# A change to a kernel

A Trainium2 kernel in Tile. Each change is traced through the code before it is run; then its result is given, and at the end why.

## The inputs

From the reference program:

~~~python
D_MODEL = 1024
BATCH = 1
SEQ = 256
DEPTH = 1
DEC_BATCH = 1
DEC_SEQ = 1024
PAST_LEN = 128
N_GROUPS = 4
D_POOL = D_MODEL
D_CONV = D_MODEL
D_FNET = D_MODEL
G_POOL = D_POOL // N_GROUPS
G_FNET = D_FNET // N_GROUPS
POOL_WINDOWS = (2, 4, 8, 16)
CONV_WIDTH = 31
CONV_PAD = CONV_WIDTH // 2
D_FF = 4 * D_MODEL
D_PLE = 256
N_BRANCH = 3
D_IN = D_POOL + 2 * D_CONV + D_FNET + N_BRANCH * D_MODEL
SPLITS = (D_POOL, D_POOL + 2 * D_CONV, D_POOL + 2 * D_CONV + D_FNET)
EPS = 1e-6
kernel_name = "hybrid_pool_conv_fourier_encoder"
_first_inputs = setup_inputs
_narrow_inputs = setup_inputs
~~~

The reference program's inputs, by name, type and shape:

~~~text
x_prompt: float32 [1, 256, 1024]
x_sample: float32 [1, 1024, 1024]
p_prompt: float32 [1, 1, 256, 256]
p_sample: float32 [1, 1, 1024, 256]
norm_mix_g: float32 [1, 1024]
w_in: float32 [1, 1024, 7168]
b_gate: float32 [1, 3072]
pool_w: float32 [1, 4, 256, 256]
pool_scale: float32 [1, 1024]
conv_w: float32 [1, 31, 1024]
conv_b: float32 [1, 1024]
conv_ln_g: float32 [1, 1024]
conv_ln_b: float32 [1, 1024]
conv_out_w: float32 [1, 1024, 1024]
fnet_w: float32 [1, 4, 256, 256]
w_o: float32 [1, 1024, 1024]
norm_ff_g: float32 [1, 1024]
w_ff1: float32 [1, 1024, 4096]
w_ff2: float32 [1, 4096, 1024]
norm_ple_g: float32 [1, 1024]
w_ple_gate: float32 [1, 1024, 1024]
w_ple_proj: float32 [1, 256, 1024]
final_norm_g: float32 [1024]
~~~

## The kernel

This version passes the check below. Parts that the changes do not touch are left out, as marked.

~~~python
from collections import deque
import numpy as np
import concourse.bass as bass
import concourse.tile as tile
from concourse import mybir
F32 = mybir.dt.float32
F32R = mybir.dt.float32r
AF = mybir.ActivationFunctionType
ALU = mybir.AluOpType
P = 128
KT = 8
S = 1024
R = 256
T = S + R
SLOT = 1288
WIDE = 1328
GAP = 15
TAPS = 31
CW = S + GAP + R
NB = ((0, 512), (512, 512), (1024, 256))
EW, OW = 642, 638
EPS = 1e-6
V_GMIX, V_GFF, V_GPLE, V_GFIN, V_BG, V_PS, V_CB, V_LG, V_LB, V_CWT = 0, 8, 16, 24, 32, 56, 64, 72, 80, 88
NV = V_CWT + KT * TAPS
NEDGE = 4 * 40
NCONST = NV + P + 10 + 1 + 4 + NEDGE
class Weights:
    def __init__(self, nc, pool, units):
        self.nc, self.pool, self.units = nc, pool, units
        self.raw, self.split = {}, {}
        self.loaded = self.prepared = self.at = 0
    def load(self, upto, parts=1):
        todo = []
        while self.loaded < min(upto, len(self.units)):
            i = self.loaded
            if self.units[i][1] is not None:
                self.raw[i] = self.pool.tile([P, 1024], F32, tag="wr", bufs=2, name=f"wr{i}")
# ... lines 38 to 46 left out
    def load_into(self, tiles):
        for t in tiles:
            self.nc.sync.dma_start(out=t[:, :1024], in_=self.units[self.loaded][1])
            self.raw[self.loaded] = t[:, :1024]
            self.loaded += 1
    def prepare_parts(self, parts):
        raw = self.raw.pop(self.prepared)
        hi, lo = self.operands()
        for c in range(0, 1024, 1024 // parts):
            cols = slice(c, c + 1024 // parts)
            self.nc.vector.tensor_copy(out=hi[:, cols], in_=raw[:, cols])
            self.nc.vector.tensor_tensor(out=lo[:, cols], in0=raw[:, cols], in1=hi[:, cols].bitcast(F32),
                                         op=ALU.subtract)
            yield
    def operands(self):
        i = self.prepared
        self.prepared += 1
        self.split[i] = tuple(self.pool.tile([P, 1024], F32R, tag=t, bufs=3, name=f"{t}{i}") for t in ("wh", "wl"))
        return self.split[i]
    def prepare(self, upto):
        nc = self.nc
        while self.prepared < min(upto, len(self.units)):
# ... lines 69 to 77 left out
            (nc.gpsimd if eng in "pq" else nc.vector).tensor_tensor(
                out=lo, in0=raw, in1=hi[:, :].bitcast(F32), op=ALU.subtract)
    def next(self, ahead=2, loads=3):
        i = self.at
        self.at += 1
        self.prepare(i + 1 + ahead)
        self.load(i + loads + ahead)
        return self.split.pop(i)
def trunk_tile(tc, nc, a):
    from contextlib import ExitStack
    with ExitStack() as ctx:
        _trunk(ctx, tc, nc, a)
def _trunk(ctx, tc, nc, a):
    cp = ctx.enter_context(tc.tile_pool(name="const", bufs=1))
    wp = ctx.enter_context(tc.tile_pool(name="wts", bufs=2))
    bp = ctx.enter_context(tc.tile_pool(name="big", bufs=1))
    dp = ctx.enter_context(tc.tile_pool(name="spill", bufs=1, space=bass.MemoryType.DRAM))
    pm = ctx.enter_context(tc.tile_pool(name="pm", bufs=2, space=bass.MemoryType.PSUM))
    pq = ctx.enter_context(tc.tile_pool(name="pq", bufs=2, space=bass.MemoryType.PSUM))
    ctx.enter_context(tc.manual_schedule(engines={mybir.EngineType.SP}))
    dve, act, pe, pool, sp = nc.vector, nc.scalar, nc.tensor, nc.gpsimd, nc.sync
    BUFS = dict(R=16, F=8, v=2, c=2, q=2, s=3)
    count = [0]
    def slot(tag, dt=F32, name="x"):
        count[0] += 1
        cols = WIDE if tag in "vc" else SLOT
        return bp.tile([P, cols], dt, tag=tag, bufs=BUFS[tag], name=f"{name}{count[0]}")
    def spill(cols, name):
        count[0] += 1
        return dp.tile([P, cols], F32, tag=f"{name}{count[0]}", name=f"d_{name}{count[0]}")
    def mm_psum():
        count[0] += 1
        return pm.tile([P, 1536], F32, tag="mm", name=f"mm{count[0]}")
    def sm_psum():
        count[0] += 1
        return pq.tile([P, 512], F32, tag="sm", name=f"sm{count[0]}")
    def f32(ap):
        return ap.bitcast(F32)
    cst = cp.tile([P, NCONST], F32, name="cst")
# ... lines 117 to 123 left out
    last_scale = cst[:, o:o + 4].rearrange("p (i s) -> p i s", i=2)
    o += 4
    edge = cst[:, o:o + NEDGE]
    mean_col = cp.tile([P, 1], F32, name="mean_col")
    dve.memset(mean_col, 1.0 / 1024.0)
    def vec(base, i):
        return cst[:, base + i:base + i + 1]
    bg = deque()
    def pump(budget):
        while bg and budget > 0:
            try:
                budget -= next(bg[0])
            except StopIteration:
                bg.popleft()
    def drain():
        pump(1e9)
    def passes(ps, w, x, wc, xo, blocks, first, last, between=None):
        (wh, wl), (xh, xl) = w, x
        for n, (ww, xx) in enumerate(((wh, xh), (wh, xl), (wl, xh))):
            for po, xb, size in blocks:
                ins = pe.matmul(ps[:, po:po + size], ww[:, wc:wc + P], xx[:, xo + xb:xo + xb + size],
                                start=first and n == 0, stop=last and n == 2)
                if between:
                    next(between, None)
        return ins
    TB = tuple((b, b, n) for b, n in NB)
    def mtile(ps, w, xs, wcs, blocks=TB, xo=0, first=True, last=True):
        for j, (x, wc) in enumerate(zip(xs, wcs)):
            passes(ps, w, x, wc, xo, blocks, first and j == 0, last and j == len(xs) - 1)
    def split(src, tag, name, cols=T, lo_tag=None, eng=dve):
        hi = slot(tag, dt=F32R, name=name + "h")
        lo = slot(lo_tag or tag, dt=F32R, name=name + "l")
        act.activation(out=hi[:, :cols], in_=src[:, :cols], func=AF.Copy)
        eng.tensor_tensor(out=lo[:, :cols], in0=src[:, :cols], in1=f32(hi[:, :cols]), op=ALU.subtract)
        return hi, lo
    def token_rsqrt(ss, lo=0, hi=T):
        n = (hi - lo) // P
        pc = sm_psum()
        for _ in token_sums(pc, ss, lo, hi):
            pass
        return rsqrt_of(pc, n)
    def token_sums(pc, ss, lo=0, hi=T):
        for j in range((hi - lo) // P):
            pe.matmul(pc[:, j:j + 1], ss[:, lo + j * P:lo + (j + 1) * P], ones_col, start=True, stop=True)
            yield
    def rsqrt_of(pc, n):
        count[0] += 1
        c = cp.tile([P, 10], F32, tag="cmp", bufs=2, name=f"cmp{count[0]}")
        r = cp.tile([P, 10], F32, tag="cmr", bufs=2, name=f"cmr{count[0]}")
        dve.tensor_scalar(out=c[:, :n], in0=pc[:, :n], scalar1=1.0 / 1024.0, scalar2=EPS,
                          op0=ALU.mult, op1=ALU.add)
        pool.tensor_tensor(out=r[:, :n], in0=c[:, :n], in1=mhalf[:, :n], op=ALU.pow)
        return r
    def token_rows(r, dst, lo=0, hi=T, by_dma=True):
        n = (hi - lo) // P
        if by_dma:
# ... lines 180 to 182 left out
            rt = cp.tile([10, P], F32, tag="cmt", bufs=1, name=f"cmt{count[0]}")
            act.activation(out=rt[:n, :], in_=ps[:n, :P], func=AF.Copy)
            d = dp.tile([1, T], F32, tag=f"rt{count[0]}", name=f"d_rt{count[0]}")
# ... lines 186 to 195 left out
    def token_stat(ss, dst, by_dma=True):
        token_rows(token_rsqrt(ss), dst, by_dma=by_dma)
    def stat_steps(ss, dst, k0, k1):
        r = []
        return {k0: lambda: r.append(token_rsqrt(ss)), k1: lambda: token_rows(r[0], dst)}
# ... lines 201 to 222 left out
    def row_tile(name):
        count[0] += 1
        return cp.tile([P, T], F32, tag="rb", bufs=1, name=f"{name}_{count[0]}")
    W = Weights(nc, wp, units)
    K8 = [k * P for k in range(KT)]
    def pool_raw(b, tag):
        t = slot(tag, name="wpr")
        sp.dma_start(out=t[:, :1024], in_=a["w_pool"][b])
        return t
    PARTS = (slice(0, 512), slice(512, T)), (slice(0, T),)
# ... lines 233 to 243 left out
    F = []
# ... lines 245 to 253 left out
    ph, mw_t, mw_d, X = [], [], [], []
    ss = slot("c", name="ss")
    def square(k):
        if k == 0:
            act.activation(out=ss[:, :T], in_=F[k][:, :T], func=AF.Square)
        else:
            sq = slot("v", name="sq")
            if k == 1:
                pool.tensor_tensor(out=sq[:, :T], in0=F[k][:, :T], in1=F[k][:, :T], op=ALU.mult)
            else:
                act.activation(out=sq[:, :T], in_=F[k][:, :T], func=AF.Square)
            dve.tensor_tensor(out=ss[:, :T], in0=ss[:, :T], in1=sq[:, :T], op=ALU.add)
    def proj(ps, w, i, k, between=None):
        passes(ps, w, ph[k], k * 512 + (i % 4) * P, 0, TB, k == 0, k == 1, between)
    prj = {}
    def proj_out(i, ps):
        st = slot("R" if i < 5 else "s", name="prj")
        act.activation(out=st[:, :T], in_=ps[:, :T], func=AF.Copy)
        prj[i] = st
    def proj_spill(i):
        sp.dma_start(out=proj_d[:, i * T:(i + 1) * T], in_=prj.pop(i)[:, :T])
# ... lines 275 to 287 left out
    def channel_map_out(g, pm_, ps_):
        t = slot("cv"[g % 2], dt=F32R, name="mw")
        for src, h, l, n in ((pm_[:, :512], t[:, :512], t[:, 512:1024], 512),
                             (ps_[:4], mid[0][:4, g * 256:(g + 1) * 256], mid[1][:4, g * 256:(g + 1) * 256], 256)):
            act.activation(out=h, in_=src, func=AF.Copy)
            dve.tensor_tensor(out=l, in0=src, in1=f32(h), op=ALU.subtract)
        mw_t.append(t)
    def xn_scale(k):
        dve.scalar_tensor_tensor(out=F[k][:, :T], in0=F[k][:, :T], scalar=vec(V_GMIX, k), in1=rb,
                                 op0=ALU.mult, op1=ALU.mult)
    def pool_slots():
        return slot("R", dt=F32R, name="wph"), slot("R", dt=F32R, name="wpl")
    def pool_split(raw, hi, lo):
        dve.tensor_copy(out=hi[:, :1024], in_=raw[:, :1024])
        dve.tensor_tensor(out=lo[:, :1024], in0=raw[:, :1024], in1=f32(hi[:, :1024]), op=ALU.subtract)
    first_u = []
    def fold_step(g, h, eng=act):
        w, m = W.next(0, 1), wp[g // 2]
        ps = mm_psum()
# ... lines 307 to 332 left out
    def map_step(g, w):
        return g, *channel_map(g, w, sm_psum(), sm_psum()[:, :256])
    xnh = []
    def xn_hi(k):
        hi = slot("R", dt=F32R, name="xnh")
        xnh.append(hi)
        return act.activation(out=hi[:, :T], in_=F[k][:, :T], func=AF.Copy)
    def xn_lo(k, eng=dve):
        lo = slot("R", dt=F32R, name="xnl")
        ins = eng.tensor_tensor(out=lo[:, :T], in0=F[k][:, :T], in1=f32(xnh[k][:, :T]), op=ALU.subtract)
        X.append((xnh[k], lo))
        return ins
    E = mybir.EngineType
    with tc.manual_schedule(engines={E.PE, E.DVE, E.Activation, E.Pool}):
# ... lines 347 to 354 left out
        for _ in steps:
            pass
        ct = slot("R", dt=F32R, name="ct")
# ... lines 358 to 361 left out
        pss = [mm_psum(), mm_psum()]
        for k, blocks, inner in ((0, TB[:1], 1), (0, TB[1:], 1), (1, TB, 0)):
# ... lines 364 to 367 left out
            for j, n in order:
                ww, xx = ((wh, xh), (wl, xh), (wh, xl))[j]
                wc = k * 512 + n * P
                for po, xb, size in blocks:
                    pe.matmul(pss[n][:, po:po + size], ww[:, wc:wc + P], xx[:, xb:xb + size],
                              start=k == 0 and j == 0, stop=k == 1 and j == 2)
        square(0)
        square(1)
        proj_out(0, pss[0])
        square(2)
        pool.dma_start(out=ct[:, :1156], in_=a["dft"][4][:, :1156])
        proj_out(1, pss[1])
        square(3)
        W.load_into(raws)
        def proj_tile(i):
            ps = mm_psum()
            proj(ps, w, i, 0)
            proj(ps, w, i, 1)
            return ps
# ... lines 387 to 389 left out
        proj_out(3, proj_tile(3))
        w = W.next(0, 0)
        ps = proj_tile(4)
        square(6)
# ... lines 394 to 404 left out
        ps = mm_psum()
# ... lines 406 to 408 left out
        ps = mm_psum()
# ... lines 410 to 420 left out
        mid = [slot("q", dt=F32R, name="mid") for _ in range(2)]
        wf = W.next(0, 1)
        channel_map_out(*map_step(0, wf))
        fold_step(0, 0)
# ... lines 425 to 432 left out
        xn_scale(0)
        wf = W.next(0, 1)
        channel_map_out(*map_step(2, wf))
        xn_hi(0)
# ... lines 437 to 465 left out
        xn_scale(6)
        xn_lo(5, pool)
        xn_hi(6)
        xn_lo(6)
# ... lines 470 to 472 left out
        for t in mw_t:
            mw_d.append(spill(1024, "mw"))
            sp.dma_start(out=mw_d[-1], in_=f32(t[:, :1024]))
        wu = [W.next(0, 3), W.next(0, 3)]
        pss_u = [mm_psum(), mm_psum()]
        for k in range(10):
            for n in range(2):
                j = k - 2 * n
                if 0 <= j < KT:
                    passes(pss_u[n], wu[n], X[j], K8[j], 0, TB, j == 0, j == KT - 1)
    msp_d = dp.tile([16, 1024], F32, tag="msp", name="d_msp")
    for n, t in enumerate((mid[0], mid[1], mid[0], mid[0])):
        act.dma_start(out=msp_d[4 * n:4 * n + 4, :], in_=f32(t[:4, :1024]))
    def fold(k):
        x = F[k]
        t = slot("s", name="fold")
        act.activation(out=t[:, 0:513:512], in_=x[:, 0:513:512], func=AF.Copy)
        dve.tensor_tensor(out=t[:, 1:512], in0=x[:, 1:512], in1=x[:, 1023:512:-1], op=ALU.add)
        yield .62
        dve.tensor_tensor(out=t[:, 513:1024], in0=x[:, 1:512], in1=x[:, 1023:512:-1], op=ALU.subtract)
        yield .62
        dve.tensor_tensor(out=x[:, 513:640], in0=x[:, 1025:1152], in1=x[:, 1279:1152:-1], op=ALU.add)
        dve.tensor_tensor(out=x[:, 642:769], in0=x[:, 1025:1152], in1=x[:, 1279:1152:-1], op=ALU.subtract)
        act.activation(out=x[:, 512:642:129], in_=x[:, 1024:1153:128], func=AF.Copy)
        act.activation(out=x[:, 640:641], in_=t[:, 256:257], func=AF.Copy)
        yield .4
        dve.tensor_tensor(out=x[:, 0:256], in0=t[:, 0:256], in1=t[:, 512:256:-1], op=ALU.add)
        dve.tensor_tensor(out=x[:, 256:512], in0=t[:, 0:256], in1=t[:, 512:256:-1], op=ALU.subtract)
        yield .67
        dve.tensor_tensor(out=x[:, 769:1024], in0=t[:, 513:768], in1=t[:, 1023:768:-1], op=ALU.subtract)
        dve.tensor_tensor(out=x[:, 1024:1280], in0=t[:, 513:769], in1=t[:, 1023:767:-1], op=ALU.add)
        yield .67
    pooled_d = [None] * 8
    def pooled(i, u):
        win = 1 + i // 2
        e = edge[:, (win - 1) * 40:win * 40]
        s, lo, hi = u, 0, 1304
        bufs = [slot("c", name="w1"), slot("c", name="w2")]
# ... lines 511 to 521 left out
        for c0, c1, e0 in ((8, 16, 0), (1024, 1048, 8), (1288, 1296, 32)):
            dve.tensor_tensor(out=s[:, c0:c1], in0=s[:, c0:c1], in1=e[:, e0:e0 + c1 - c0], op=ALU.mult)
        r = bufs[win % 2]
        for c0, n, o0 in ((8, S, 0), (1040, R, S)):
            dve.scalar_tensor_tensor(out=r[:, o0:o0 + n], in0=s[:, c0:c0 + n], scalar=1.0 / (1 << win),
                                     in1=u[:, c0:c0 + n], op0=ALU.mult, op1=ALU.subtract)
        pooled_d[i] = spill(T, "pl")
        act.dma_start(out=pooled_d[i], in_=r[:, :T])
        yield 1.8
    def pair(xs, blocks=TB, between=()):
        between = dict(between)
        ws = [W.next(), W.next(1)]
        pss = [mm_psum(), mm_psum()]
        for k in range(len(xs) + 2):
            for n in range(2):
                j = k - 2 * n
                if 0 <= j < len(xs):
                    ins = passes(pss[n], ws[n], xs[j], K8[j], 0, blocks, j == 0, j == len(xs) - 1)
            if k in between:
                with tc.issue_after(ins.ins):
                    between[k]()
        return pss
    inside = {}
    def single():
        w = W.next()
        ps = mm_psum()
        for j in range(KT):
            ins = passes(ps, w, X[j], K8[j], 0, TB, j == 0, j == KT - 1)
            if j in inside:
                with tc.issue_after(ins.ins):
                    inside.pop(j)()
        return ps
    def up_evac(i, ps):
        u = slot("v", name="up")
        for c0, c1 in ((0, 8), (1032, 1040), (1296, 1304)):
            pool.memset(u[:, c0:c1], 0.0)
        act.activation(out=u[:, 8:1032], in_=ps[:, :S], func=AF.Copy)
        act.activation(out=u[:, 1040:1296], in_=ps[:, S:T], func=AF.Copy)
        return u
    gate_d = []
    def gate(i):
        ps = single()
        st = slot("s", name="gt")
        act.activation(out=st[:, :T], in_=ps[:, :T], func=AF.Sigmoid, bias=vec(V_BG, i))
        d = spill(T, "gate")
        act.dma_start(out=d, in_=st[:, :T])
        gate_d.append(d)
    Z = []
    def zsplit(k):
        Z.append(split(F[k], "svcqFFFF"[k], "z", lo_tag="svcqFFFs"[k]))
        yield 1.4
    def fold_weights(g):
        p, m = slot("s", name="wf"), slot("s", name="wf")
        act.dma_start(out=p[:, :1024], in_=w_in[16 + 2 * g])
        act.dma_start(out=m[:, :1024], in_=w_in[17 + 2 * g])
        t = row_tile("wf")
        dve.tensor_tensor(out=t[:, :1024], in0=p[:, :1024], in1=m[:, :1024], op=ALU.add)
        yield 1.14
        dve.tensor_tensor(out=m[:, :1024], in0=p[:, :1024], in1=m[:, :1024], op=ALU.subtract)
        act.dma_start(out=folded[g], in_=t[:, :1024])
        act.dma_start(out=folded[4 + g], in_=m[:, :1024])
        yield 1.14
    fold_q = [fold(k) for k in range(KT)]
    for i, ps in enumerate(pss_u):
        bg.append(pooled(7 - i, up_evac(i, ps)))
        bg.append(fold_q.pop(0))
    with tc.issue_after(last[0].ins), tc.issue_after(last[1].ins):
        pump(12)
    for i in range(2, 8):
        ps = single()
        u = up_evac(i, ps)
        bg.append(pooled(7 - i, u))
        bg.append(fold_q.pop(0))
        if i < 6:
            bg.append(fold_weights(i - 2))
        with tc.issue_after(last[0].ins), tc.issue_after(last[1].ins):
            pump(13)
    bg.extend(zsplit(k) for k in range(KT - 1))
    for i in range(2):
        gate(i)
        pump(13)
    bg.append(zsplit(KT - 1))
    drain()
    EB = ((0, 0, 322), (512, 322, 320))
    OB = ((0, 0, 320), (512, 320, 318))
    u_d = {}
    def u_evac(key, ps, blocks, cols):
        st = slot("F", dt=F32R, name="u")
        for po, xo, n in blocks:
            act.activation(out=st[:, xo:xo + n], in_=ps[:, po:po + n], func=AF.Copy)
            dve.tensor_tensor(out=st[:, cols + xo:cols + xo + n], in0=ps[:, po:po + n],
                              in1=f32(st[:, xo:xo + n]), op=ALU.subtract)
        if key == ("e", "sp"):
            d = dp.tile([16, EW], F32, tag="usp", name="d_usp")
            for r, (r0, c0) in enumerate(((0, 0), (0, 0), (0, cols), (4, 0))):
                act.dma_start(out=d[4 * r:4 * r + 4, :], in_=f32(st[r0:r0 + 4, c0:c0 + cols]))
        else:
# ... lines 619 to 621 left out
    for g in range(4):
        w = W.next()
        ps = mm_psum()
        mtile(ps, w, Z, K8, EB)
        u_evac(("e", g), ps, EB, EW)
    wh, wl = W.next()
    dve.tensor_copy(out=wh.rearrange("p (k j) -> p k j", k=KT)[:, :, 4:8],
                    in_=f32(wl.rearrange("p (k j) -> p k j", k=KT)[:, :, 0:4]))
    ps = mm_psum()
    for k in range(KT):
        for n in range(2):
            for po, xb, size in EB:
                pe.matmul(ps[:, po:po + size], wh[:, K8[k]:K8[k] + P], Z[k][n][:, xb:xb + size],
                          start=k == 0 and n == 0, stop=k == KT - 1 and n == 1)
    u_evac(("e", "sp"), ps, EB, EW)
    for g in range(4):
        w = W.next()
        ps = mm_psum()
        mtile(ps, w, Z, K8, OB, xo=EW)
        u_evac(("o", g), ps, OB, OW)
    C = [None] * 8
    lsum = []
    def conv(i, v):
        acc = [slot("c", name="acc") for _ in range(2)]
        wt = lambda tap: vec(V_CWT, i * TAPS + tap)
        dve.tensor_scalar(out=acc[0][:, :CW], in0=v[:, 0:CW], scalar1=wt(0), scalar2=vec(V_CB, i),
                          op0=ALU.mult, op1=ALU.add)
        yield .9
        dve.tensor_scalar(out=acc[1][:, :CW], in0=v[:, 1:1 + CW], scalar1=wt(1), scalar2=None, op0=ALU.mult)
        yield .9
        for tap in range(2, TAPS):
            d = acc[tap % 2]
            dve.scalar_tensor_tensor(out=d[:, :CW], in0=v[:, tap:tap + CW], scalar=wt(tap), in1=d[:, :CW],
                                     op0=ALU.mult, op1=ALU.add)
            yield 1.48
        c = slot("F", name="vc")
# ... lines 658 to 661 left out
        if i == 0:
            t = slot("q", name="lsum")
            lsum.append(t)
            act.activation(out=t[:, :T], in_=c[:, :T], func=AF.Copy)
        else:
            t = lsum[0]
            dve.tensor_tensor(out=t[:, :T], in0=t[:, :T], in1=c[:, :T], op=ALU.add)
        yield 1.4
    SW, waiting, free = [], deque(), []
    def swish_splits():
        while free and waiting:
            SW.append(split(C[waiting.popleft()], "R", "sw"))
            yield 1.4
    def layernorm():
        t = lsum[0]
        mu = slot("v", name="mu")
        def mean():
            for b, n in NB:
                ps = sm_psum()
                pe.matmul(ps[:, :n], mean_col.to_broadcast([P, P]), t[:, b:b + n], start=True, stop=True)
                act.activation(out=mu[:, b:b + n], in_=ps[:, :n], func=AF.Copy)
        inside[6] = mean
        yield 1e9
        ss = slot("v", name="lss")
        for i in range(8):
            c = C[i]
            dve.tensor_tensor(out=c[:, :T], in0=c[:, :T], in1=mu[:, :T], op=ALU.subtract)
            yield 1.4
            if i == 0:
                act.activation(out=ss[:, :T], in_=c[:, :T], func=AF.Square)
            else:
# ... lines 693 to 695 left out
                yield 1.4
        rb = row_tile("rb")
        inside.update(stat_steps(ss, rb, 2, 6))
        yield 1e9
        yield 1e9
        for i in range(8):
            c = C[i]
            dve.tensor_tensor(out=c[:, :T], in0=c[:, :T], in1=rb, op=ALU.mult)
            yield 1.4
            sg = slot("c", name="sw")
            act.activation(out=c[:, :T], in_=c[:, :T], func=AF.Identity, scale=vec(V_LG, i), bias=vec(V_LB, i))
            act.activation(out=sg[:, :T], in_=c[:, :T], func=AF.Sigmoid)
            dve.tensor_tensor(out=c[:, :T], in0=c[:, :T], in1=sg[:, :T], op=ALU.mult)
            yield 1.4
            waiting.append(i)
            yield from swish_splits()
    for i in range(8):
        pg = single()
        sg = slot("s", name="sg")
        act.activation(out=sg[:, :T], in_=pg[:, :T], func=AF.Sigmoid)
        pump(13.5)
        pa = single()
        v = slot("v", name="vp")
        for c0 in (0, GAP + S, GAP + S + GAP + R):
            pool.memset(v[:, c0:c0 + GAP], 0.0)
        dve.tensor_tensor(out=v[:, GAP:GAP + S], in0=pa[:, :S], in1=sg[:, :S], op=ALU.mult)
        dve.tensor_tensor(out=v[:, 2 * GAP + S:2 * GAP + T], in0=pa[:, S:T], in1=sg[:, S:T], op=ALU.mult)
        bg.append(conv(i, v))
        pump(12)
# ... lines 725 to 727 left out
    bg.append(layernorm())
    for i in range(16, 24):
        gate(i)
        if i == 23:
            free.append(True)
            bg.appendleft(swish_splits())
        pump(13.5)
    drain()
    def reload(d, tag="s", name="rl", cols=T, dt=F32):
        t = slot(tag, dt=dt, name=name)
        (pool if dt == F32R else sp).dma_start(out=t[:, :cols], in_=d)
        return t
    X = SW
    M = [None] * 8
    D = [None] * 4
    def dft_load(i, tag):
        D[i] = slot(tag, dt=F32R, name="dft")
        pool.dma_start(out=D[i], in_=a["dft"][i])
    def contribute(m, gt, product):
        if M[m] is None:
            M[m] = slot("F", name="m")
            product(M[m])
        else:
            product(gt)
            dve.tensor_tensor(out=M[m][:, :T], in0=M[m][:, :T], in1=gt[:, :T], op=ALU.add)
    def conv_out(m, ps, gt):
        contribute(m, gt, lambda d: dve.tensor_tensor(
            out=d[:, :T], in0=ps[:, :T], in1=gt[:, :T], op=ALU.mult))
    def pool_out(m, r, gt):
        contribute(m, gt, lambda d: dve.scalar_tensor_tensor(
            out=d[:, :T], in0=r[:, :T], scalar=vec(V_PS, m), in1=gt[:, :T], op0=ALU.mult, op1=ALU.mult))
    MW, UP = {}, {}
    def m_load(g):
        t = MW[g] = slot("v", dt=F32R, name="mw")
        pool.dma_start(out=t[:, :1024], in_=mw_d[g])
        pool.dma_start(out=t[:16, 1024:1280], in_=msp_d[:, g * 256:(g + 1) * 256])
    def u_load(par, g):
        UP[(par, g)] = reload(u_d[(par, g)], "c", "u" + par, 2 * (EW if par == "e" else OW), F32R)
    def usp_load():
        nonlocal usp
        usp = slot("R", dt=F32R, name="usp")
        pool.dma_start(out=usp[:16, :EW], in_=u_d[("e", "sp")])
    usp = None
    PAIRS = ((("e", 0), ("e", 128)), (("e", 256), ("e", 384)), (("e", 512), ("o", 0)),
             (("o", 127), ("o", 254)), (("o", 382), ("o", 510)))
    evac = []
    def channel_dft(g, loc):
        ue, uo = UP.pop(("e", g)), UP.pop(("o", g))
        mw = MW.pop(g)
        for j, pair in enumerate(PAIRS):
            ps = sm_psum()
            t = slot("R", dt=F32R, name="pp")
            for q, (par, c0) in enumerate(pair):
                out = ps[:, q * 256:(q + 1) * 256]
                u, width, mo = (ue, EW, 0) if par == "e" else (uo, OW, 256)
                for z, (uu, mm) in enumerate(((0, mo), (0, 512 + mo), (width, mo))):
                    pe.matmul(out, u[:, uu + c0:uu + c0 + P], mw[:, mm:mm + 256],
                              start=z == 0, stop=par == "o" and z == 2)
                if par == "e":
                    pe.matmul(out, usp[:16, c0:c0 + P], mw[:16, 1024:1280], start=False, stop=True)
                loc[(par, c0)] = ((t, q * 256), (t, 512 + q * 256))
            act.activation(out=t[:, :512], in_=ps[:, :512], func=AF.Copy)
            evac.append(dve.tensor_tensor(out=t[:, 512:1024], in0=ps[:, :512], in1=f32(t[:, :512]), op=ALU.subtract))
            if j == 2:
                ps = sm_psum()
                count[0] += 1
                last = loc["last"] = cp.tile([P, 8], F32, tag="last", bufs=2, name=f"last{count[0]}")
                for ct in range(2):
                    out = ps[:, 2 * ct:2 * ct + 2]
                    for z, (uu, mm) in enumerate(((0, 0), (0, 512), (EW, 0))):
                        pe.matmul(out, mw[:, mm + ct * P:mm + (ct + 1) * P], ue[:, uu + EW - 2:uu + EW],
                                  start=z == 0, stop=False)
                    pe.matmul(out, mw[:16, 1024 + ct * P:1024 + (ct + 1) * P], usp[:16, EW - 2:EW],
                              start=False, stop=True)
                for ct in range(2):
                    evac.append(dve.tensor_tensor(
                        out=last[:, 4 * ct:4 * ct + 4].rearrange("p (i s) -> p i s", i=2),
                        in0=ps[:, 2 * ct:2 * ct + 2, None].to_broadcast([P, 2, 2]), in1=last_scale, op=ALU.mult))
                if g < 3:
                    u_load("e", g + 1)
            if j == 4 and g < 3:
                u_load("o", g + 1)
            yield
    gated = []
    def gate_add(keep=0):
        while len(gated) > keep:
            m, y, gt = gated.pop(0)
            if m > 4:
                dve.tensor_tensor(out=y[:, :T], in0=y[:, :T], in1=gt[:, :T], op=ALU.mult)
            dve.tensor_tensor(out=M[m][:, :T], in0=M[m][:, :T], in1=y[:, :T], op=ALU.add)
    def position_dft(g, loc):
        for ct in range(2):
            m = 2 * g + ct
            gt = reload(gate_d[16 + m])
            ps = mm_psum()
            def tab(i, o0, n):
                return D[i][:, o0:o0 + n], D[i + 1][:, o0:o0 + n]
            def terms(out, *ts):
                for j, (key, (hi, lo)) in enumerate(ts):
                    (th, oh), (tl, ol) = loc[key]
                    for n, (t, off, c) in enumerate(((th, oh, hi), (tl, ol, hi), (th, oh, lo))):
                        pe.matmul(out, t[:, off + ct * P:off + (ct + 1) * P], c,
                                  start=j == 0 and n == 0, stop=j == len(ts) - 1 and n == 2)
            terms(ps[:, 0:258], (("e", 0), tab(0, 0, 258)), (("e", 128), tab(0, 258, 258)))
            yield
            terms(ps[:, 1024:1280], (("e", 256), tab(2, 0, 256)), (("e", 384), tab(2, 256, 256)))
            yield
            terms(ps[:, 512:768], (("o", 127), tab(0, 516, 256)), (("o", 254), tab(0, 772, 256)))
            yield
            terms(ps[:, 768:1024], (("o", 382), tab(2, 512, 256)), (("o", 510), tab(2, 768, 256)))
            yield
            terms(ps[:, 1280:1536], (("e", 512), tab(2, 1024, 256)), (("o", 0), tab(0, 1028, 256)))
            bs = slot("s", name="bs")
            act.activation(out=bs[:, :512], in_=ps[:, 512:1024], func=AF.Copy)
            y = slot("q", name="y")
            add = [loc["last"][:, 4 * ct + n:4 * ct + n + 1] for n in range(4)]
            for e in range(2):
                dve.scalar_tensor_tensor(out=y[:, 2 * e:512:4], in0=ps[:, e:256:2], scalar=add[e],
                                         in1=bs[:, e:256:2], op0=ALU.add, op1=ALU.subtract)
                dve.scalar_tensor_tensor(out=y[:, 1020 + 2 * e:512:-4], in0=ps[:, 2 - e:256:2], scalar=add[e],
                                         in1=bs[:, 2 - e:256:2], op0=ALU.add, op1=ALU.add)
            act.activation(out=y[:, 512:513], in_=ps[:, 256:257], func=AF.Identity, bias=add[0])
            dve.tensor_tensor(out=y[:, 1:512:2], in0=ps[:, 1024:1280], in1=bs[:, 256:512], op=ALU.subtract)
            evac.append(dve.tensor_tensor(out=y[:, 1023:512:-2], in0=ps[:, 1024:1280], in1=bs[:, 256:512],
                                          op=ALU.add))
            for e in range(2):
                act.activation(out=y[:, S + e:T:2], in_=ps[:, 1280 + e:1536:2], func=AF.Identity, bias=add[2 + e])
            if m < 5:
                pool.tensor_tensor(out=y[:, :T], in0=y[:, :T], in1=gt[:, :T], op=ALU.mult)
            gated.append((m, y, gt))
            yield
    steps = [("conv", 0), ("conv", 1)] + [("pool", 0), ("pool", 1)]
    steps += [s for m in range(2, 5) for s in (("conv", m), ("pool", 2 * m - 2), ("pool", 2 * m - 1))]
    steps += [("conv", m) for m in range(5, 8)]
    def step_load(kind, m):
        if kind == "conv":
            return reload(gate_d[8 + m], "s", "gt")
        return reload(pooled_d[m], "vc"[m % 2], "pl"), reload(gate_d[m], "q", "gt")
    loc = [{} for _ in range(4)]
    ahead = deque(step_load(*s) for s in steps[:2])
    for n, (kind, m) in enumerate(steps):
        if n + 2 < len(steps):
            ahead.append(step_load(*steps[n + 2]))
        now = ahead.popleft()
        if kind == "pool":
            pool_out(m, *now)
            continue
        if m == 5:
            m_load(0)
            m_load(1)
            u_load("e", 0)
            u_load("o", 0)
        if m == 7:
            first = channel_dft(0, loc[0])
            inside.update({0: lambda: (usp_load(), dft_load(0, "R")),
                           1: lambda: dft_load(1, "R"),
                           2: lambda: (dft_load(2, "R"), dft_load(3, "R"))})
            inside.update({k: lambda: next(first) for k in range(4, KT)})
        if m == 0:
            pss = pair(X)
        conv_out(m, pss[m] if m < 2 else single(), now)
    X = []
    with tc.manual_schedule(engines={mybir.EngineType.PE}):
        next(first)
        for _ in first:
            pass
        for g in range(4):
            pos = position_dft(g, loc[g])
            if g < 3:
                chan = channel_dft(g + 1, loc[g + 1])
                for n, c in enumerate("PPPPPCPCPCPCPCP"):
                    next(pos if c == "P" else chan)
                    if n in (7, 13):
                        with tc.issue_after(evac[-1].ins):
                            gate_add(int(n == 7))
                for _ in chan:
                    pass
            if g < 2:
                m_load(g + 2)
            if g == 3:
                X += [split(M[k], "R", "mg", eng=pool) for k in range(3)]
            for n, _ in enumerate(pos):
                if g == 3 and n == 4:
                    gate_add()
    X += [split(M[k], "R", "mg", eng=pool if k == 3 else dve) for k in range(3, 5)]
    gate_add()
    X += [split(M[k], "R", "mg") for k in range(5, KT)]
    H = [None] * 8
    ss = None
    def square_sum(i, ss, h, lo=0, hi=T, tag="v", sq_tag="q"):
        if ss is None:
            ss = slot(tag, name="hss")
            act.activation(out=ss[:, lo:hi], in_=h[:, lo:hi], func=AF.Square)
        else:
            sq = slot(sq_tag, name="hsq")
            act.activation(out=sq[:, lo:hi], in_=h[:, lo:hi], func=AF.Square)
            dve.tensor_tensor(out=ss[:, lo:hi], in0=ss[:, lo:hi], in1=sq[:, lo:hi], op=ALU.add)
        return ss
    def scaled_split(h, g, name):
        hi = slot("R", dt=F32R, name=name + "h")
        lo = slot("R", dt=F32R, name=name + "l")
        act.activation(out=hi[:, :T], in_=h[:, :T], func=AF.Copy, scale=g)
        dve.scalar_tensor_tensor(out=lo[:, :T], in0=h[:, :T], scalar=g, in1=f32(hi[:, :T]),
                                 op0=ALU.mult, op1=ALU.subtract)
        return hi, lo
    def h_evac(i, ps):
        nonlocal ss
        x = reload(a["xT"][i])
        H[i] = slot("F", name="h")
        dve.tensor_tensor(out=H[i][:, :T], in0=ps[:, :T], in1=x[:, :T], op=ALU.add)
        ss = square_sum(i, ss, H[i])
    for i, ps in enumerate(pair(X)):
        h_evac(i, ps)
    for i in range(2, 8):
        h_evac(i, single())
    X = [scaled_split(H[k], vec(V_GFF, k), "hn") for k in range(KT)]
    rb = row_tile("rb")
    stat = stat_steps(ss, rb, 2, 4)
    ss = None
    XP = []
    for j in range(8):
        hid = []
        pss = pair(X, between=stat) if j == 0 else []
        for i in range(4):
            if j == 0 and i < 2:
                ps = pss[i]
            else:
                ps = single()
            t = slot("s", name="ff")
            dve.scalar_tensor_tensor(out=t[:, :T], in0=ps[:, :T], scalar=0.0, in1=rb, op0=ALU.max, op1=ALU.mult)
            act.activation(out=t[:, :T], in_=t[:, :T], func=AF.Square)
            hi = slot(("v", "v", "c", "c")[i], dt=F32R, name="hh")
            lo = slot(("q", "q", "s", "s")[i], dt=F32R, name="hl")
            act.activation(out=hi[:, :T], in_=t[:, :T], func=AF.Copy)
            dve.tensor_tensor(out=lo[:, :T], in0=t[:, :T], in1=f32(hi[:, :T]), op=ALU.subtract)
            hid.append((hi, lo))
        for q in range(4):
            w = W.next()
            pss2 = [mm_psum(), mm_psum()]
            for ks in ((0, 1), (2, 3)) if q == 0 else ((0, 1, 2, 3),):
                for n in range(2):
                    mtile(pss2[n], w, [hid[k] for k in ks], [k * 256 + n * P for k in ks],
                          first=ks[0] == 0, last=ks[-1] == 3)
            for n in range(2):
                h = H[2 * q + n]
# ... lines 973 to 978 left out
    kept = {}
    fs = None
    def first_gate(i, ps, pj):
        nonlocal fs
        t = slot("s", name="pg")
        for po, xo, m in TB[:2]:
            dve.tensor_tensor(out=t[:, xo:xo + m], in0=ps[:, po:po + m], in1=rb2[:, xo:xo + m], op=ALU.mult)
        act.activation(out=t[:, :S], in_=t[:, :S], func=AF.Sigmoid)
        yield
        dve.tensor_tensor(out=t[:, :S], in0=t[:, :S], in1=pj[:, :S], op=ALU.mult)
        dve.tensor_tensor(out=H[i][:, :S], in0=H[i][:, :S], in1=t[:, :S], op=ALU.add)
        yield
        sq = slot("q", name="hsq")
        act.activation(out=sq[:, :S], in_=H[i][:, :S], func=AF.Square)
        yield
        if fs is None:
            fs = sq
        else:
            dve.tensor_tensor(out=fs[:, :S], in0=fs[:, :S], in1=sq[:, :S], op=ALU.add)
    pss = pair(XP, TB[:2], stat)
    for i in range(8):
        pj = slot("s", name="pj")
        act.dma_start(out=pj[:, :S], in_=proj_d[:, i * T:i * T + S])
        if i < 2:
            ps = pss[i]
        else:
            w = W.next() if i < 7 else W.next(0, 4)
            if i > 4:
                kept[i] = w
# ... lines 1008 to 1010 left out
        if i < 7:
            for _ in steps:
                pass
        if i == 3:
            pj2 = [slot("c", name="pj") for _ in range(2)]
            for h in range(2):
                sp.dma_start(out=pj2[h][:, :4 * R].rearrange("p (k t) -> p k t", t=R),
                             in_=proj_d.rearrange("p (k t) -> p k t", t=T)[:, 4 * h:4 * h + 4, S:T])
    with tc.manual_schedule(engines={E.PE, E.DVE, E.Activation, E.Pool}):
        next(steps)
        wk = slot("v", name="wk")
        tk = slot("s", name="tk")
        order = (7, 6, 5, 0, 1, 2, 3, 4)
        fs2 = wk[:, :R]
        pss = {}
        def quarter(t, n):
            return t[:, (n % 4) * R:(n % 4 + 1) * R]
        def gate_a(n):
            t = quarter(tk, n)
            dve.tensor_tensor(out=t, in0=pss[n][:, :R], in1=rb2[:, S:T], op=ALU.mult)
            act.activation(out=t, in_=t, func=AF.Sigmoid)
        def gate_b(n):
            i = order[n]
            t = quarter(tk, n)
            h = H[i][:, S:T]
            dve.tensor_tensor(out=t, in0=t, in1=quarter(pj2[i // 4], i), op=ALU.mult)
            dve.tensor_tensor(out=h, in0=h, in1=t, op=ALU.add)
        def gate_c(n, eng, between=lambda: None):
            i = order[n]
            h = H[i][:, S:T]
            sq = wk[:, (1 + n % 4) * R:(2 + n % 4) * R] if n else fs2
            act.activation(out=sq, in_=h, func=AF.Square)
            between()
            if n:
                eng.tensor_tensor(out=fs2, in0=fs2, in1=sq, op=ALU.add)
            act.activation(out=quarter(hy[i // 4], i), in_=h, func=AF.Copy, scale=vec(V_GFIN, i))
        def out_first(i, eng):
            y = H[i][:, :S]
            if eng is dve:
                dve.scalar_tensor_tensor(out=y, in0=y, scalar=vec(V_GFIN, i), in1=rb[:, :S],
                                         op0=ALU.mult, op1=ALU.mult)
            else:
                eng.tensor_tensor(out=y, in0=y, in1=rb[:, :S], op=ALU.mult)
            sp.dma_start(out=a["yT"][i][:, :S], in_=y)
        by_dve = {4: (0, 1), 5: (2,), 6: (3,)}
        by_pool = {4: (4,), 7: (5,)}
        base = W.at
        for n, i in enumerate(order):
            w = kept[i] if i in kept else W.next(0, 1)
            if n == 3:
                r = token_rsqrt(fs, 0, S)
                W.prepare(base + 3)
            if n == 4:
                hy = [slot("q", name="hy") for _ in range(2)]
                token_rows(r, rb, 0, S, by_dma=False)
            pss[n] = mm_psum()
            mtile(pss[n], w, XP, K8, ((0, S, R),))
            if n > 1:
                gate_b(n - 2)
            for m in {4: (0, 1)}.get(n, (n - 3,) if n > 4 else ()):
                gate_c(m, pool)
            for k in by_dve.get(n, ()):
                out_first(k, dve)
            if n < 2:
                next(steps)
            if n == 7:
                gate_b(6)
# ... lines 1078 to 1081 left out
            if n == 1:
                next(steps, None)
            if n == 0:
                W.load_into([slot("s", name="wr") for _ in range(2)])
            for k in by_pool.get(n, ()):
                out_first(k, pool)
            if n != 2:
                W.prepare(base + n + 1)
            if 0 < n < 3:
                k = 3 + n
                act.activation(out=H[k][:, :S], in_=H[k][:, :S], func=AF.Copy, scale=vec(V_GFIN, k))
        gate_b(7)
        gate_c(7, dve)
# ... lines 1095 to 1097 left out
        token_rows(r, rb, S, T, by_dma=False)
        for q in (2, 3, 0, 1):
            y = hy[q // 2][:, (q % 2) * 2 * R:(q % 2 + 1) * 2 * R].rearrange("p (k t) -> p k t", t=R)
            dve.tensor_tensor(out=y, in0=y, in1=rb[:, None, S:T].to_broadcast([P, 2, R]), op=ALU.mult)
            (sp, act)[q % 2].dma_start(out=a["yT"][2 * q:2 * q + 2, :, S:T].rearrange("k p t -> p k t"), in_=y)
def _round12(x):
    m, e = np.frexp(x.astype(np.float32).astype(np.float64))
    return np.ldexp(np.round(m * 4096.0) / 4096.0, e).astype(np.float32)
def _dft_tables():
    t = np.zeros((5, P, SLOT), np.float64)
    s = np.arange(P)[:, None].astype(np.float64)
    pi = np.pi
    def put(i, o, v):
        t[i, :, o:o + v.shape[1]] = v
    e = np.arange(258)[None, :]
    d = np.arange(256)[None, :]
    odd = 2 * d + 1
    for h in range(2):
# ... lines 1116 to 1130 left out
    put(0, 1028, b)
    c = np.arange(P)[None, :]
    for k in range(2):
        put(4, k * P, np.cos(2 * pi * (((s + 128 * k) * c) % 256) / 256))
# ... lines 1135 to 1147 left out
        def factor(size, t):
            cnt = min(t + h - 1, size - 1) - max(t - h, 0) + 1
            return win / cnt
# ... lines 1151 to 1156 left out
def _layout(i):
    f = np.float32
    def unit(w, m):
        return w.reshape(KT, P, m, P).transpose(2, 1, 0, 3).reshape(m, P, KT * P)
    out = {}
    out["xT"] = np.ascontiguousarray(np.concatenate([i["x_sample"][0], i["x_prompt"][0]], 0).T).reshape(KT, P, T)
    out["pT"] = np.ascontiguousarray(np.concatenate([i["p_sample"][0, 0], i["p_prompt"][0, 0]], 0).T).reshape(2, P, T)
    w = i["w_in"][0]
# ... lines 1165 to 1184 left out
    def cols_of(v, n):
        return v.reshape(n, P).T
    cst = [cols_of(i[n], m) for n, m in (
        ("norm_mix_g", 8), ("norm_ff_g", 8), ("norm_ple_g", 8), ("final_norm_g", 8), ("b_gate", 24),
        ("pool_scale", 8), ("conv_b", 8), ("conv_ln_g", 8), ("conv_ln_b", 8))]
    cst.append(i["conv_w"][0].reshape(TAPS, KT, P).transpose(2, 1, 0).reshape(P, KT * TAPS))
    cst += [np.eye(P, dtype=f), np.full((P, 10), -0.5, f), np.ones((P, 1), f),
            np.broadcast_to(np.array([1 / 512, -1 / 512, 1 / 256, -1 / 256], f), (P, 4)),
# ... lines 1193 to 1196 left out
def kernel(**inputs):
    import concourse.bacc as bacc
    from concourse.bass_utils import run_bass_kernel_spmd
    arrays = _layout({k: np.asarray(v) for k, v in inputs.items()})
    nc = bacc.Bacc("TRN2", target_bir_lowering=False, num_devices=1)
    aps = {k: nc.dram_tensor(f"in_{k}", v.shape, F32, kind="ExternalInput").ap() for k, v in arrays.items()}
    aps["yT"] = nc.dram_tensor("out_yT", (KT, P, T), F32, kind="ExternalOutput").ap()
    with tile.TileContext(nc) as tc:
        trunk_tile(tc, nc, aps)
    res = run_bass_kernel_spmd(nc, [{f"in_{k}": v for k, v in arrays.items()}], core_ids=[0])
    y = res.results[0]["out_yT"].reshape(1024, T)
    return (np.ascontiguousarray(y[:, S:].T).reshape(1, R, 1024), np.ascontiguousarray(y[:, :S].T).reshape(1, S, 1024))
~~~

## The check

Each version is built for the chip and then run in the instruction-level simulator with its race detector on. The run must end, and the outputs must be finite and agree with the reference within bounds. A version can fail by a data race, a semaphore race, a deadlock, NaN or inf, wrong values, a read of memory that it has not written, or a refusal by the build. The simulator fills memory that was never written with NaN and refuses most reads of bytes that still belong to an earlier tile. Tile gives a tile its slot at its first write; tiles of one tag take their slots in the order in which the code first writes them, while other ready work may be reordered; a deadlock over slots is found when the kernel is built. The race detector takes semaphore waits and drains, with what follows from them, as order. Queue order serves between TensorE's matmuls and transposes, except in the row-tile case below; on another engine it does not order a compute instruction's write after an earlier compute instruction's read, whatever the distance. It also counts as data races, when nothing orders them, two engines on one PSUM bank and 32-partition quadrant, reads included; two matmuls from different row tiles of one tiling mode into one bank and quadrant; and two Pool instructions in which different Q7 cores both read or both write the same 16 partitions, the cores being counted from each operand's start partition. A wait on an engine's compute instruction covers its earlier compute instructions. Most reads of SBUF or PSUM bytes last written under another tensor's name are refused, padding included.

## Change 1, to the kernel above

~~~diff
--- before.py
+++ after.py
@@ -770,7 +770,6 @@
     usp = None
     PAIRS = ((("e", 0), ("e", 128)), (("e", 256), ("e", 384)), (("e", 512), ("o", 0)),
              (("o", 127), ("o", 254)), (("o", 382), ("o", 510)))
-    evac = []
     def channel_dft(g, loc):
         ue, uo = UP.pop(("e", g)), UP.pop(("o", g))
         mw = MW.pop(g)
@@ -787,7 +786,7 @@
                     pe.matmul(out, usp[:16, c0:c0 + P], mw[:16, 1024:1280], start=False, stop=True)
                 loc[(par, c0)] = ((t, q * 256), (t, 512 + q * 256))
             act.activation(out=t[:, :512], in_=ps[:, :512], func=AF.Copy)
-            evac.append(dve.tensor_tensor(out=t[:, 512:1024], in0=ps[:, :512], in1=f32(t[:, :512]), op=ALU.subtract))
+            dve.tensor_tensor(out=t[:, 512:1024], in0=ps[:, :512], in1=f32(t[:, :512]), op=ALU.subtract)
             if j == 2:
                 ps = sm_psum()
                 count[0] += 1
@@ -800,21 +799,20 @@
                     pe.matmul(out, mw[:16, 1024 + ct * P:1024 + (ct + 1) * P], usp[:16, EW - 2:EW],
                               start=False, stop=True)
                 for ct in range(2):
-                    evac.append(dve.tensor_tensor(
+                    dve.tensor_tensor(
                         out=last[:, 4 * ct:4 * ct + 4].rearrange("p (i s) -> p i s", i=2),
-                        in0=ps[:, 2 * ct:2 * ct + 2, None].to_broadcast([P, 2, 2]), in1=last_scale, op=ALU.mult))
+                        in0=ps[:, 2 * ct:2 * ct + 2, None].to_broadcast([P, 2, 2]), in1=last_scale, op=ALU.mult)
                 if g < 3:
                     u_load("e", g + 1)
             if j == 4 and g < 3:
                 u_load("o", g + 1)
             yield
     gated = []
-    def gate_add(keep=0):
-        while len(gated) > keep:
-            m, y, gt = gated.pop(0)
-            if m > 4:
-                dve.tensor_tensor(out=y[:, :T], in0=y[:, :T], in1=gt[:, :T], op=ALU.mult)
-            dve.tensor_tensor(out=M[m][:, :T], in0=M[m][:, :T], in1=y[:, :T], op=ALU.add)
+    def gate_add():
+        m, y, gt = gated.pop(0)
+        if m > 5:
+            dve.tensor_tensor(out=y[:, :T], in0=y[:, :T], in1=gt[:, :T], op=ALU.mult)
+        dve.tensor_tensor(out=M[m][:, :T], in0=M[m][:, :T], in1=y[:, :T], op=ALU.add)
     def position_dft(g, loc):
         for ct in range(2):
             m = 2 * g + ct
@@ -837,21 +835,20 @@
             terms(ps[:, 768:1024], (("o", 382), tab(2, 512, 256)), (("o", 510), tab(2, 768, 256)))
             yield
             terms(ps[:, 1280:1536], (("e", 512), tab(2, 1024, 256)), (("o", 0), tab(0, 1028, 256)))
-            bs = slot("s", name="bs")
-            act.activation(out=bs[:, :512], in_=ps[:, 512:1024], func=AF.Copy)
+            b = [bs[:, 512 * ct:512 * ct + 256], bs[:, 512 * ct + 256:512 * ct + 512]]
+            act.activation(out=bs[:, 512 * ct:512 * ct + 512], in_=ps[:, 512:1024], func=AF.Copy)
             y = slot("q", name="y")
             add = [loc["last"][:, 4 * ct + n:4 * ct + n + 1] for n in range(4)]
             for e in range(2):
                 dve.scalar_tensor_tensor(out=y[:, 2 * e:512:4], in0=ps[:, e:256:2], scalar=add[e],
-                                         in1=bs[:, e:256:2], op0=ALU.add, op1=ALU.subtract)
+                                         in1=b[0][:, e::2], op0=ALU.add, op1=ALU.subtract)
                 dve.scalar_tensor_tensor(out=y[:, 1020 + 2 * e:512:-4], in0=ps[:, 2 - e:256:2], scalar=add[e],
-                                         in1=bs[:, 2 - e:256:2], op0=ALU.add, op1=ALU.add)
-            act.activation(out=y[:, 512:513], in_=ps[:, 256:257], func=AF.Identity, bias=add[0])
-            dve.tensor_tensor(out=y[:, 1:512:2], in0=ps[:, 1024:1280], in1=bs[:, 256:512], op=ALU.subtract)
-            evac.append(dve.tensor_tensor(out=y[:, 1023:512:-2], in0=ps[:, 1024:1280], in1=bs[:, 256:512],
-                                          op=ALU.add))
+                                         in1=b[0][:, 2 - e::2], op0=ALU.add, op1=ALU.add)
             for e in range(2):
                 act.activation(out=y[:, S + e:T:2], in_=ps[:, 1280 + e:1536:2], func=AF.Identity, bias=add[2 + e])
+            act.activation(out=y[:, 512:513], in_=ps[:, 256:257], func=AF.Identity, bias=add[0])
+            dve.tensor_tensor(out=y[:, 1:512:2], in0=ps[:, 1024:1280], in1=b[1], op=ALU.subtract)
+            dve.tensor_tensor(out=y[:, 1023:512:-2], in0=ps[:, 1024:1280], in1=b[1], op=ALU.add)
             if m < 5:
                 pool.tensor_tensor(out=y[:, :T], in0=y[:, :T], in1=gt[:, :T], op=ALU.mult)
             gated.append((m, y, gt))
@@ -885,33 +882,38 @@
             inside.update({k: lambda: next(first) for k in range(4, KT)})
         if m == 0:
             pss = pair(X)
-        conv_out(m, pss[m] if m < 2 else single(), now)
+        ps = pss[m] if m < 2 else single()
+        if m < 7:
+            conv_out(m, ps, now)
     X = []
-    with tc.manual_schedule(engines={mybir.EngineType.PE}):
-        next(first)
+    bs = row_tile("bs")
+    with tc.manual_schedule(engines={E.PE, E.DVE, E.Activation, E.Pool}):
         for _ in first:
             pass
+        conv_out(7, ps, now)
         for g in range(4):
             pos = position_dft(g, loc[g])
-            if g < 3:
-                chan = channel_dft(g + 1, loc[g + 1])
-                for n, c in enumerate("PPPPPCPCPCPCPCP"):
-                    next(pos if c == "P" else chan)
-                    if n in (7, 13):
-                        with tc.issue_after(evac[-1].ins):
-                            gate_add(int(n == 7))
-                for _ in chan:
-                    pass
+            if g == 3:
+                break
+            chan = channel_dft(g + 1, loc[g + 1])
+            for n, c in enumerate("PPPPPCPCPCPCPCP"):
+                next(pos if c == "P" else chan)
+                if n == 11 and g > 0:
+                    gate_add()
+            for _ in chan:
+                pass
             if g < 2:
                 m_load(g + 2)
-            if g == 3:
-                X += [split(M[k], "R", "mg", eng=pool) for k in range(3)]
-            for n, _ in enumerate(pos):
-                if g == 3 and n == 4:
-                    gate_add()
-    X += [split(M[k], "R", "mg", eng=pool if k == 3 else dve) for k in range(3, 5)]
-    gate_add()
-    X += [split(M[k], "R", "mg") for k in range(5, KT)]
+            gate_add()
+        X += [split(M[k], "R", "mg", eng=(pool, dve, pool)[k]) for k in range(2)]
+        for n in range(5):
+            next(pos)
+        X += [split(M[2], "R", "mg", eng=pool)]
+        for _ in pos:
+            pass
+        while gated:
+            gate_add()
+    X += [split(M[k], "R", "mg") for k in range(3, KT)]
     H = [None] * 8
     ss = None
     def square_sum(i, ss, h, lo=0, hi=T, tag="v", sq_tag="q"):
~~~

### Trace

1. The hunks, in the diff's order.
   - Hunk 1 deletes `evac = []`.
   - Hunk 2 makes the pair subtraction a plain DVE call (tile `pp`, tag "R", `sm` banks).
   - Hunk 3 does the same for the `last` products. `gate_add` now pops exactly one entry, and its DVE gate test goes from `m > 4` to `m > 5`.
   - Hunk 4 moves `bs` from tag "s" to an outer tile. Half `ct` is at columns 512*ct to 512*ct+512, and views `b[0]` and `b[1]` are used. The Activation writes of `y` change order.
   - Hunk 5 delays `conv_out(7, …)` past the rest of `first`. It creates `bs = row_tile("bs")` (tag "rb", bufs=1) and widens the manual schedule from PE to PE, DVE, Activation and Pool. It also rearranges the `gate_add` calls, leaves the loop at g == 3 and moves the splits of `M[0..2]`.

2. Removal of `evac`. Does a reader remain? Its printed users were the three appends and `tc.issue_after(evac[-1].ins)`, and all of them go. `E` is defined earlier as `E = mybir.EngineType`, so the new name resolves. Closed.

3. Operands of `bs`. The tile has T = 1280 columns and 1024 are used. For ct=1, `b[0]` is 512:768 and `b[1]` is 768:1024.
   - For e=0, `b[0][:, 2::2]` has 127 elements, and `y[:, 1020:512:-4]` runs 1020 to 516, also 127.
   - For e=1, `b[0][:, 1::2]` has 128, and 1022 down to 514 gives 128.
   - `b[0][:, e::2]` has 128, as has `y[:, 2*e:512:4]`.
   
   Each DVE instruction has one PSUM tensor and one SBUF tensor. `act.activation` writes each half before DVE reads it, under the same tile. Reuse of a half by the next g is a write after reads, which Tile tracks and semaphores. Closed.

4. Does the single "rb" slot conflict with another holder? The earlier holders are the first `rb`, last read by `xn_scale`, and `fold_weights` and `layernorm`, both exhausted by `drain()` before this section. The next, `rb = row_tile("rb")` for the feed-forward, comes after the last position step. Closed.

5. `conv_out(7)` after `first`. `inside` runs `next(first)` for k = 4, 5, 6, 7, so j = 0 to 3 are done inside `single()`. `for _ in first` then runs j = 4 and ends. The old code issued j = 4 through `next(first)`. The convolution result holds one of two `mm` slots, while channel work uses `sm`. Then `conv_out` reads it, and position 0 can take the other slot and later this one. `now` still holds the m = 7 pair because `steps` ends there. Closed.

6. R slots. In g = 0 to 2 there are 4 `D` tiles, 1 `usp` and at most 5 + 5 `pp` tiles, 15 of 16. At g = 3, `usp` is finished, leaving 4 + 5 = 9. Splits of `M[0]`, `M[1]` and `M[2]` add 6 for 15. The `pp` tiles of g = 2 are last read by matmuls earlier in PE order. Closed.

7. Gate values. Who multiplies `y` by `gt` for each m? `if m < 5: pool.tensor_tensor(out=y…)` covers 0 to 4. The new `if m > 5:` in `gate_add` covers 6 and 7. For m = 5 neither line runs, and `gated.append((5, y, gt))` leads to `M[5] += y` without its gate. No printed line multiplies it elsewhere. If the kernel ran, merged channel tile 5 would be finite and wrong. This is a certain wrong-value fault, subject to anything earlier.

8. The "q" slots: `BUFS` gives q=2, and `y = slot("q", name="y")` lives until its `gate_add`. The string "PPPPPCPCPCPCPCP" holds ten P and five C. Each ct has four early yields plus one after its append, so the first `y` of a group is appended at n = 4 and the second at n = 14. Tracing `gated`:
   - g = 0: append 0 at n=4; no call at n=11 because `g > 0` fails; append 1 at n=14; final `gate_add` pops 0. List [1].
   - g = 1: append 2, list [1, 2], using the slot freed by 0. At n=11 pop 1. Append 3. Final pop 2. List [3].
   - g = 2: append 4, pop 3 at n=11, append 5, final pop 4. List [5].
   - g = 3: `break` leaves at once with `pos` created and [5] pending.

9. Continue at g = 3. The two splits use tag R. `for n in range(5): next(pos)` runs ct = 0 to its end, so `y` for m = 6 takes the second q slot and the list is [5, 6]. Both q slots are live. Then comes `split(M[2], …)`, followed by `for _ in pos: pass`, which runs ct = 1. There `y` for m = 7 is a third q tile. Its first writer is the DVE instruction `dve.scalar_tensor_tensor(out=y[:, 2 * e:512:4], …)`. The slot it needs is that of `y` for m = 5, whose last reader is the DVE add in `gate_add`.

10. Where is that add issued? Only in `while gated: gate_add()`, after `pos` is exhausted. Could another line release a slot sooner? No call stands between the g = 2 final `gate_add`, which popped 4, and that `while`. Pool does not release m = 5 or 6 either. The old code had `if g == 3 and n == 4: gate_add()` with keep=0, which emptied the list, m = 5 and 6 included, before ct = 1 allocated.

11. Could the scheduler move the add of m = 5 ahead of the m = 7 write? DVE is now in `tc.manual_schedule(engines={E.PE, E.DVE, E.Activation, E.Pool})`, and all the instructions concerned are inside that block, the `while` included. Under a manual schedule DVE keeps the code's order. The first write of m = 7 therefore stands ahead of the add that frees its slot: the write waits for the release, and the release waits behind the write on the same engine. The Activation writes of `y` for m = 7 cannot claim a slot first either: both q slots are held by m = 5 and m = 6, whose adds stand behind the DVE writes of m = 7. The cycle follows.

12. Remaining places, briefly.
   - Tag "s": `gt` for m = 5 is loaded and never read, so it is released after its DMA; 6 and 7 fit in three slots.
   - `last` has bufs=2, and groups g and g+1 coexist.
   - `m_load(g + 2)` needs a v slot, which `channel_dft(g)` finished with earlier.
   - `u_load("e", g + 1)` follows the last use of `ue` at j = 2, and the `uo` load follows j = 4.
   
   None of these blocks.

13. Weighing. Two faults were found: the ungated m = 5, which needs a completed run to show, and the q-slot cycle at m = 7, which follows from code order with two slots and three live tiles. Tile finds slot deadlocks when the kernel is built, so the cycle is met first. The forecast is a deadlock at build, with wrong values behind it if the order were somehow relaxed.

Verdict before the run: it deadlocks (chance of passing: 2 in 100).

### Result

The version deadlocked.

~~~text
DeadlockException: Deadlock detected!
Tile wh80_7637 (needed by I-7639, InstTensorCopy from kernel.py::75) is waiting for a slot of tag 'wh' of pool 'wts' (bufs=3); all of that tag's slots are held by wh77_6611, wh78_6692, wh79_7472.
Tile rl538_7630 (needed by I-7631, InstDMACopy from kernel.py::738) is waiting for a slot of tag 's' of pool 'big' (bufs=3); all of that tag's slots are held by rl515_7354, rl520_7402, rl535_7624.
Tile y522_7436 (needed by I-7437, InstTensorScalarPtr from kernel.py::843) is waiting for a slot of tag 'q' of pool 'big' (bufs=2); all of that tag's slots are held by y510_7335, y517_7388.
Tile mm534_7479 (needed by I-7507, InstMatmult from kernel.py::144) is waiting for a slot of tag 'mm' of pool 'pm' (bufs=2); all of that tag's slots are held by mm521_7404, mm533_7478.
If the tiles on a line above must be live at the same time, raise bufs= for their tag or give some of them another tag.
  line 1206, in kernel: with tile.TileContext(nc) as tc:
~~~

## Trying a fix

Steps 8 to 11 found this fault: y522 is m = 7, waiting on tag 'q' (bufs=2) held by y510 (m = 5) and y517 (m = 6). The lines for wh80, rl538 and mm534 concern later work. Step 7's missing gate for m = 5 is mended too.

~~~diff
--- before.py
+++ after.py
@@ -850,5 +850,5 @@
             dve.tensor_tensor(out=y[:, 1:512:2], in0=ps[:, 1024:1280], in1=b[1], op=ALU.subtract)
             dve.tensor_tensor(out=y[:, 1023:512:-2], in0=ps[:, 1024:1280], in1=b[1], op=ALU.add)
-            if m < 5:
+            if m < 6:
                 pool.tensor_tensor(out=y[:, :T], in0=y[:, :T], in1=gt[:, :T], op=ALU.mult)
             gated.append((m, y, gt))
@@ -909,4 +909,5 @@
         for n in range(5):
             next(pos)
+        gate_add()
         X += [split(M[2], "R", "mg", eng=pool)]
         for _ in pos:
~~~

The added gate_add() pops m = 5 before the m = 7 writes in DVE order, so at most two y tiles live. The list then holds 6 and 7, which the while empties. Pool now gates m = 5, before that add, and frees its "s" tile; 6 and 7 stay with DVE. The R count is unchanged at 15. The remaining risk is a fault hidden behind the deadlock, in left-out lines or the wider manual schedule. Chance of passing: 87 in 100.

The patched version passed the check.

The run confirms that the two hunks together pass, though not on a chip; neither was tested alone. The early `gate_add()` cures the slot cycle. It gives up deferring the m = 5 add past both g = 3 tiles on DVE. The line after `split(M[2], …)`, still before `for _ in pos:`, would also free the slot, and `m > 4` in `gate_add` would mend the gate on DVE.

## Why change 1 failed

A tile's first write waits for its slot, so no instruction that frees the slot may stand behind that write on an engine that keeps code order. The rule comes from slot assignment at first write and the widened `tc.manual_schedule`. Before the change, `if g == 3 and n == 4: gate_add()` emptied the list before m = 7. The gate is a separate rule: each m needs exactly one of the Pool and DVE tests.

On a chip. The build stops while the instructions are being ordered, so no program exists and nothing reaches a chip.

The trace in hindsight. Steps 8 to 11 decided it: two q slots, three live `y` tiles, and DVE in code order.

Step 6 holds: the eight `SW` pairs are last read by the matmuls of the last `single()`, earlier in PE order than the loop over g, so its counts of 15 stand. Step 5 has a false phrase, "the m = 7 pair": for "conv", `step_load` returns one gate tile, which does not change the outcome.

Step 7's ungated m = 5 is a real second fault by the code; the patched version removes it with `m < 6`. No run shows that fault alone. Step 12's closing of tag "s" was not tested separately.

To carry over. When releases of a tile are moved later, or an engine is put under a manual schedule, count the tiles live at each first write against `bufs`. Where that write would find every slot held, check that everything that frees one of the slots can run before it. A release of another slot may follow the write, as the add of m = 6 does in the patched version.
